# A change to a kernel

A Trainium2 kernel in Tile. Each change is traced through the code before it is run; then its result is given, and at the end why.

## The inputs

From the reference program:

~~~python
D_MODEL = 2048
BATCH = 1
SEQ = 256
DEPTH = 2
MIX_WIDTH = D_MODEL
HEAD_DIM = 128
Q_BLOCK = 128
SB_WIDTH = MIX_WIDTH // 2
SB_HEADS = SB_WIDTH // HEAD_DIM
SC_WIDTH = MIX_WIDTH - SB_WIDTH
SC_GROUPS = SC_WIDTH // HEAD_DIM
CONV_WIDTH = 3
CHUNK = 128
SG_WIDTH = MIX_WIDTH // 2
SG_GROUP_DIM = 128
SG_GROUPS = SG_WIDTH // SG_GROUP_DIM
FOX_WIDTH = MIX_WIDTH - SG_WIDTH
FOX_HEADS = FOX_WIDTH // HEAD_DIM
IN_AB = 3 * SB_WIDTH + 3 * SC_WIDTH
IN_CD = 2 * SG_WIDTH + 3 * FOX_WIDTH + FOX_HEADS
D_FF = 5632
EPS = 1e-6
kernel_name = "hybrid_stickbreak_shortconv_chunkgmlp_fox_block"
_drawn_inputs = setup_inputs
def setup_inputs(seed: int = 0) -> dict:
    key = jax.random.key(seed)
    ks = iter(jax.random.split(key, 32))
    f32 = jnp.float32
    def w(shape, fan_in):
        return jax.random.normal(next(ks), shape, f32) * (fan_in ** -0.5)
    def gain(n):
        return 1.0 + 0.02 * jax.random.normal(next(ks), (n,), f32)
    inp = {}
    inp["x"] = jax.random.normal(next(ks), (BATCH, SEQ, D_MODEL), f32)
    inp["l0_mix_norm_g"] = gain(D_MODEL)
    inp["l0_w_in"] = w((D_MODEL, IN_AB), D_MODEL)
    inp["l0_sc_conv_w"] = w((CONV_WIDTH, SC_WIDTH), CONV_WIDTH)
    inp["l0_w_out"] = w((MIX_WIDTH, D_MODEL), MIX_WIDTH)
    inp["l0_ffn_norm_g"] = gain(D_MODEL)
    inp["l0_ffn_up"] = w((D_MODEL, 2 * D_FF), D_MODEL)
    inp["l0_ffn_conv_w"] = w((CONV_WIDTH, 2 * D_FF), CONV_WIDTH)
    inp["l0_ffn_down"] = w((D_FF, D_MODEL), D_FF)
    inp["l1_mix_norm_g"] = gain(D_MODEL)
    inp["l1_w_in"] = w((D_MODEL, IN_CD), D_MODEL)
    inp["l1_fox_b_f"] = 1.0 + 0.5 * jax.random.normal(next(ks), (FOX_HEADS,), f32)
    inp["l1_sg_w"] = w((SG_GROUPS, CHUNK, CHUNK), CHUNK)
    inp["l1_sg_b"] = 1.0 + 0.1 * jax.random.normal(next(ks), (SG_GROUPS, CHUNK), f32)
    inp["l1_sg_norm_g"] = gain(SG_WIDTH)
    inp["l1_w_out"] = w((MIX_WIDTH, D_MODEL), MIX_WIDTH)
    inp["l1_ffn_norm_g"] = gain(D_MODEL)
    inp["l1_ffn_up"] = w((D_MODEL, 2 * D_FF), D_MODEL)
    inp["l1_ffn_conv_w"] = w((CONV_WIDTH, 2 * D_FF), CONV_WIDTH)
    inp["l1_ffn_down"] = w((D_FF, D_MODEL), D_FF)
    inp["final_norm_g"] = gain(D_MODEL)
    return inp
def setup_inputs(seed=0):
    import zlib
    import numpy as np
    out = dict(_drawn_inputs(seed))
    spreads = {}
    factors = {'l0_ffn_norm_g': 4.036,
     'l1_mix_norm_g': 4.796,
     'l1_sg_norm_g': 72.167,
     'l1_ffn_norm_g': 23.494,
     'final_norm_g': 23.655,
     'l1_sg_b': 2.948,
     'l1_fox_b_f': 2.993}
    for name, (base, spread) in spreads.items():
        noise = np.random.default_rng([zlib.crc32(name.encode()), seed]).standard_normal(out[name].shape)
        drawn = base * np.exp(spread * noise) if base else spread * noise
        out[name] = __import__('jax').numpy.asarray(drawn.astype(out[name].dtype))
    for name, factor in factors.items():
        out[name] = (out[name] * factor).astype(out[name].dtype)
    return out
~~~

## The kernel

This version passes the check below.

~~~python
import math
from collections import deque
from contextlib import ExitStack
import concourse.bass as bass
import concourse.tile as tile
from concourse import mybir
from concourse._compat import with_exitstack
F32 = mybir.dt.float32
F32R = mybir.dt.float32r
BF16 = mybir.dt.bfloat16
AF = mybir.ActivationFunctionType
ALU = mybir.AluOpType
AX = mybir.AxisListType
P = 128
T = 256
D = 2048
KD = D // P
DFF = 5632
HD = 128
NEG = -3.0e38
EPS = 1e-6
QSCALE = HD ** -0.5
GELU_C = math.sqrt(2.0 / math.pi)
RAW_BUFS = 5
HI_BUFS = 4
LO_BUFS = 4
ACT_BUFS = 18
T1_BUFS = 20
T2_BUFS = 4
MM_BUFS = 5
AT_BUFS = 3
HP = 400
START = [("x", 0), ("w", 0), ("x", 1), ("w", 1), ("x", 2), ("w", 2), ("x", 3), ("w", 3)]
@with_exitstack
def trunk(
    ctx: ExitStack,
    tc: tile.TileContext,
    x,
    l0_mix_norm_g,
    l0_w_in,
    l0_sc_conv_w,
    l0_w_out,
    l0_ffn_norm_g,
    l0_ffn_up,
    l0_ffn_conv_w,
    l0_ffn_down,
    l1_mix_norm_g,
    l1_w_in,
    l1_fox_b_f,
    l1_sg_w,
    l1_sg_b,
    l1_sg_norm_g,
    l1_w_out,
    l1_ffn_norm_g,
    l1_ffn_up,
    l1_ffn_conv_w,
    l1_ffn_down,
    final_norm_g,
    out,
):
    nc = tc.nc
    cp = ctx.enter_context(tc.tile_pool(name="cp", bufs=1))
    rawp = ctx.enter_context(tc.tile_pool(name="rawp", bufs=RAW_BUFS))
    hip = ctx.enter_context(tc.tile_pool(name="hip", bufs=HI_BUFS))
    lop = ctx.enter_context(tc.tile_pool(name="lop", bufs=LO_BUFS))
    actp = ctx.enter_context(tc.tile_pool(name="actp", bufs=ACT_BUFS))
    t1p = ctx.enter_context(tc.tile_pool(name="t1p", bufs=T1_BUFS))
    t2p = ctx.enter_context(tc.tile_pool(name="t2p", bufs=T2_BUFS))
    smp = ctx.enter_context(tc.tile_pool(name="smp", bufs=8))
    mmp = ctx.enter_context(tc.tile_pool(name="mmp", bufs=MM_BUFS, space=bass.MemoryType.PSUM))
    atp = ctx.enter_context(tc.tile_pool(name="atp", bufs=AT_BUFS, space=bass.MemoryType.PSUM))
    uid = [0]
    def nm(s):
        uid[0] += 1
        return f"{s}_{uid[0]}"
    def t1(s="t"):
        return t1p.tile([P, T], F32, tag="t1", name=nm(s))
    def t2(s="u"):
        return t2p.tile([P, 768], F32, tag="t2", name=nm(s))
    def at(s="at"):
        return atp.tile([P, 512], F32, tag="at", name=nm(s))
    def small(w=1):
        return smp.tile([P, 8], F32, tag="sm", name=nm("sm"))[:, :w]
    ident = cp.tile([P, P], F32, name="ident")
    nc.gpsimd.memset(ident, 1.0)
    nc.gpsimd.affine_select(out=ident, in_=ident, pattern=[[-1, P]], compare_op=ALU.is_equal,
                            fill=0.0, base=0, channel_multiplier=1)
    ones = cp.tile([P, P], F32, name="ones")
    nc.gpsimd.memset(ones, 1.0)
    nc.scalar.activation(small(2), ones[:, :2], AF.Sqrt)
    nones = cp.tile([P, P], F32, name="nones")
    nc.gpsimd.memset(nones, -1.0)
    ntri = cp.tile([P, P], F32, name="ntri")
    nc.gpsimd.affine_select(out=ntri, in_=nones, pattern=[[-1, P]], compare_op=ALU.is_ge,
                            fill=0.0, base=0, channel_multiplier=1)
    ntri_r = cp.tile([P, P], F32R, name="ntri_r")
    nc.vector.tensor_copy(ntri_r, ntri)
    nones_r = cp.tile([P, P], F32R, name="nones_r")
    nc.vector.tensor_copy(nones_r, nones)
    idb = cp.tile([P, P], BF16, name="idb")
    nc.vector.tensor_copy(idb, ident)
    m01 = cp.tile([P, P], F32, name="m01")
    nc.gpsimd.affine_select(out=m01, in_=ones, pattern=[[1, P]], compare_op=ALU.is_gt,
                            fill=0.0, base=0, channel_multiplier=-1)
    zb = cp.tile([P, P], BF16, name="zb")
    nc.gpsimd.memset(zb, 0.0)
    sb_neg = cp.tile([P, P], BF16, name="sb_neg")
    nc.gpsimd.affine_select(out=sb_neg, in_=zb, pattern=[[1, P]], compare_op=ALU.is_gt,
                            fill=NEG, base=0, channel_multiplier=-1)
    fx_neg = cp.tile([P, P], BF16, name="fx_neg")
    nc.gpsimd.affine_select(out=fx_neg, in_=zb, pattern=[[-1, P]], compare_op=ALU.is_ge,
                            fill=NEG, base=0, channel_multiplier=1)
    g0row = cp.tile([KD, P], F32, name="g0row")
    nc.scalar.dma_start(g0row, l0_mix_norm_g.rearrange("(r p) -> r p", p=P))
    NV = 4 * KD + 8 + 24
    vrow = cp.tile([NV, P], F32, name="vrow")
    g0 = cp.tile([P, KD], F32, name="g0")
    vec = cp.tile([P, NV], F32, name="vec")
    def gcol(i, kt):
        if i == 0:
            return g0[:, kt:kt + 1]
        return vec[:, (i - 1) * KD + kt:(i - 1) * KD + kt + 1]
    def sgn(g):
        return vec[:, 4 * KD + g:4 * KD + g + 1]
    def scw(k, g):
        c = 4 * KD + 8 + k * 8 + g
        return vec[:, c:c + 1]
    waiting, active, limit = deque(), [], [1]
    def tick():
        while waiting and len(active) < limit[0]:
            active.append(waiting.popleft())
        for t in list(active):
            if next(t, 0) == 0:
                active.remove(t)
    def drain():
        while waiting or active:
            tick()
    def rsqrt_of(dst, ss, scale, mk):
        v = mk()
        nc.vector.tensor_scalar(out=v, in0=ss, scalar1=scale[0], scalar2=scale[1], op0=ALU.mult, op1=ALU.add)
        s = mk()
        nc.scalar.activation(s, v, AF.Sqrt)
        r = mk()
        nc.vector.reciprocal(r, s)
        nc.vector.tensor_mul(s, r, r)
        nc.vector.tensor_mul(s, s, v)
        nc.vector.tensor_scalar(out=s, in0=s, scalar1=-0.5, scalar2=1.5, op0=ALU.mult, op1=ALU.add)
        nc.vector.tensor_mul(dst, r, s)
    res = [cp.tile([P, T], F32, tag=f"res{k}", name=f"res{k}") for k in range(KD)]
    sq = cp.tile([P, T], F32, name="sq")
    rstd = cp.tile([P, T], F32, name="rstd")
    rtok = cp.tile([P, 2], F32, name="rtok")
    xg = [None] * KD
    def square(kt):
        sqt = sq if kt == 0 else t1("sqt")
        nc.scalar.activation(sqt, res[kt], AF.Square)
        if kt:
            nc.vector.tensor_add(sq, sq, sqt)
    def make_xg(src, kt, i):
        xg[kt] = cp.tile([P, 2, T], F32R, tag=f"xg{kt}", name=nm("xg"))
        nc.scalar.activation(xg[kt][:, 0, :], src, AF.Copy, scale=gcol(i, kt))
        nc.vector.scalar_tensor_tensor(out=xg[kt][:, 1, :], in0=src, scalar=gcol(i, kt),
                                       in1=xg[kt][:, 0, :].bitcast(F32), op0=ALU.mult, op1=ALU.subtract)
    def norm_task(delay, tokens):
        for _ in range(delay):
            yield 1
        ps = at("ss")
        nc.tensor.matmul(ps[:, :T], lhsT=ones, rhs=sq, start=True, stop=True)
        rsqrt_of(rstd, ps[:, :T], (1.0 / D, EPS), lambda: t1("rs"))
        if tokens:
            for b in range(2):
                d = t1("dg")[:, :P]
                nc.vector.scalar_tensor_tensor(out=d, in0=rstd[:, b * P:(b + 1) * P], scalar=1.0, in1=ident,
                                               op0=ALU.mult, op1=ALU.mult, accum_out=rtok[:, b:b + 1])
    def load(w, r0, col0, halves=False):
        raw = rawp.tile([P, 4, 512], F32, tag="raw", name=nm("raw"))
        src = w[r0:r0 + 512, col0:col0 + 512].rearrange("(k p) n -> p k n", p=P)
        if halves:
            step = 1 if halves == 2 else 2
            for k in range(0, 4, step):
                nc.sync.dma_start(raw[:, k:k + step], src[:, k:k + step])
        else:
            nc.sync.dma_start(raw, src)
        return raw
    def split(rawv, shape=(2, 512), parts=1):
        hi = hip.tile([P, *shape], F32R, tag="hi", name=nm("hi"))
        lo = lop.tile([P, *shape], F32R, tag="lo", name=nm("lo"))
        step = shape[0] // parts
        for i in range(0, shape[0], step):
            c = slice(i, i + step)
            nc.scalar.copy(hi[:, c], rawv[:, c])
            nc.vector.tensor_tensor(out=lo[:, c], in0=rawv[:, c], in1=hi[:, c].bitcast(F32), op=ALU.subtract)
        return hi, lo
    def mm2(ps, hi, lo, a, start, stop):
        nc.tensor.matmul(ps, lhsT=hi, rhs=a.rearrange("p s t -> p (s t)"), start=start, stop=False)
        nc.tensor.matmul(ps[:, :T], lhsT=lo, rhs=a[:, 0, :], start=False, stop=stop)
    def new_ps():
        return mmp.tile([P, 512], F32, tag="mm", name=nm("mm"))
    early = []
    def gemm(w, row0, col0, acts, order=None, pre=None):
        nj = len(acts) // 4
        order = order or list(range(nj))
        pss = [new_ps() for _ in range(4)]
        for j in order:
            if pre and j == 0:
                pre(0)
            by_row = pre is not None and j < 3
            raw = early[j] if pre else load(w, row0 + j * 512, col0)
            for h in range(2):
                if by_row:
                    hi, lo = split(raw[:, 2 * h:2 * h + 2, :], parts=2 if j == 0 else 1)
                    ns, ks = range(4), range(2)
                else:
                    hi, lo = split(raw[:, :, h * 256:(h + 1) * 256], (4, 256))
                    ns, ks = range(2), range(4)
                for n in ns:
                    for k in ks:
                        m, kt = (n, j * 4 + 2 * h + k) if by_row else (2 * h + n, j * 4 + k)
                        mm2(pss[m], hi[:, k, n * P:(n + 1) * P], lo[:, k, n * P:(n + 1) * P],
                            acts[kt], kt == order[0] * 4, kt == order[-1] * 4 + 3)
                tick()
                if pre and h == 0 and j < 3:
                    pre(j + 1)
        return pss
    def gemm_tok(w, col0):
        pss = [new_ps() for _ in range(2)]
        for j in range(4):
            raw = load(w, j * 512, col0)
            for h in range(2):
                hi, lo = split(raw[:, 2 * h:2 * h + 2, :])
                for k in range(2):
                    kt = j * 4 + h * 2 + k
                    for b in range(2):
                        ah = xg[kt][:, 0, b * P:(b + 1) * P]
                        al = xg[kt][:, 1, b * P:(b + 1) * P]
                        nc.tensor.matmul(pss[b], lhsT=ah, rhs=hi[:, k, :], start=(kt == 0), stop=False)
                        nc.tensor.matmul(pss[b], lhsT=ah, rhs=lo[:, k, :], start=False, stop=False)
                        nc.tensor.matmul(pss[b], lhsT=al, rhs=hi[:, k, :], start=False, stop=(kt == KD - 1))
                tick()
        outs = []
        for b in range(2):
            y = actp.tile([P, 512], F32, tag="act", name=nm("vt"))
            nc.scalar.activation(y, pss[b], AF.Copy, scale=rtok[:, b:b + 1])
            outs.append(y)
        return outs
    def split_act(src):
        a = actp.tile([P, 2, T], F32R, tag="act", name=nm("act"))
        nc.scalar.copy(a[:, 0, :], src)
        nc.vector.tensor_tensor(out=a[:, 1, :], in0=src, in1=a[:, 0, :].bitcast(F32), op=ALU.subtract)
        return a
    def evac(ps, scale=None):
        y = t1("y")
        with tc.high_priority(offset=HP):
            nc.scalar.copy(y, ps[:, T:])
            nc.vector.tensor_tensor(out=y, in0=ps[:, :T], in1=y, op=ALU.add)
        if scale is None:
            nc.vector.tensor_mul(y, y, rstd)
        else:
            nc.vector.scalar_tensor_tensor(out=y, in0=y, scalar=scale, in1=rstd, op0=ALU.mult, op1=ALU.mult)
        return y
    def proj(w, col0, scale=None, pre=None):
        return [evac(ps, scale) for ps in gemm(w, 0, col0, xg, pre=pre)]
    def conv3(y, wc):
        a = t1("cv")
        nc.scalar.activation(a, y, AF.Copy, scale=wc(2))
        nc.vector.scalar_tensor_tensor(out=a[:, 1:], in0=y[:, :T - 1], scalar=wc(1), in1=a[:, 1:],
                                       op0=ALU.mult, op1=ALU.add)
        nc.vector.scalar_tensor_tensor(out=a[:, 2:], in0=y[:, :T - 2], scalar=wc(0), in1=a[:, 2:],
                                       op0=ALU.mult, op1=ALU.add)
        return a
    def add_res(w, row0, acts, done=None, order=None):
        for g in range(4):
            pss = gemm(w, row0, g * 512, acts, order)
            for n, ps in enumerate(pss):
                kt = g * 4 + n
                with tc.high_priority(offset=HP):
                    nc.vector.tensor_add(res[kt], ps[:, :T], res[kt])
                    nc.vector.tensor_add(res[kt], ps[:, T:], res[kt])
                if done:
                    done(kt)
    def to_norm(i):
        def done(kt):
            make_xg(res[kt], kt, i)
            square(kt)
        return done
    def attend(pA, pB, v, h):
        po = at("po")
        nc.tensor.matmul(po[:, :T], lhsT=v[0][:, h * P:(h + 1) * P], rhs=pA, start=True, stop=False)
        nc.tensor.matmul(po[:, P:T], lhsT=v[1][:, h * P:(h + 1) * P], rhs=pB, start=False, stop=True)
        a = actp.tile([P, 2, T], F32R, tag="act", name=nm("act"))
        nc.scalar.copy(a[:, 0, :], po[:, :T])
        nc.vector.tensor_tensor(out=a[:, 1, :], in0=po[:, :T], in1=a[:, 0, :].bitcast(F32), op=ALU.subtract)
        return a
    mm = nc.tensor.matmul
    def stick(dst, idx, qs, ks, v, h0):
        zA, zB = at("zA"), at("zB")
        A = zA.rearrange("p (h t) -> p h t", h=2)
        B = zB[:, :T].rearrange("p (h t) -> p h t", h=2)
        zB = zB[:, :T]
        flags = dict(skip_group_check=True)
        for i in range(2):
            mm(A[:, i, :], lhsT=ks[h0 + i][:, :P], rhs=qs[h0 + i], start=(i == 0), stop=True, **flags)
            mm(B[:, i, :], lhsT=ks[h0 + i][:, P:T], rhs=qs[h0 + i][:, P:T], start=(i == 0), stop=True, **flags)
        e, sp = t2("e"), t2("sp")
        mask = m01.unsqueeze(1).to_broadcast([P, 2, P])
        for z, c in ((zA, slice(0, 512)), (zB, slice(512, 768))):
            nc.scalar.activation(e[:, c], z, AF.Abs)
            nc.scalar.activation(e[:, c], e[:, c], AF.Exp, scale=-1.0)
            nc.scalar.activation(e[:, c], e[:, c], AF.Ln, bias=ones[:, 0:1])
            nc.vector.scalar_tensor_tensor(out=sp[:, c], in0=z, scalar=0.0, in1=e[:, c], op0=ALU.max, op1=ALU.add)
        spA = sp[:, :512].rearrange("p (h t) -> p h t", h=2)
        spB = sp[:, 512:].rearrange("p (h t) -> p h t", h=2)
        nc.vector.tensor_mul(spA[:, :, :P], spA[:, :, :P], mask)
        nc.vector.tensor_mul(spB, spB, mask)
        parts = []
        for c in (slice(0, 512), slice(512, 768)):
            hi = actp.tile([P, 512], F32R, tag="act", name=nm("sh"))[:, :c.stop - c.start]
            lo = actp.tile([P, 512], F32R, tag="act", name=nm("sl"))[:, :c.stop - c.start]
            nc.scalar.copy(hi, sp[:, c])
            nc.vector.tensor_tensor(out=lo, in0=sp[:, c], in1=hi.bitcast(F32), op=ALU.subtract)
            parts.append((hi, lo))
        yield 1
        yield 1
        yield 1
        yield 1
        for x_ in parts[0]:
            mm(zA, lhsT=ntri_r, rhs=x_, start=False, stop=False, **flags)
        for x_ in parts[1]:
            mm(A[:, :, P:], lhsT=nones_r, rhs=x_, start=False, stop=False, **flags)
            mm(zB, lhsT=ntri_r, rhs=x_, start=False, stop=False, **flags)
        for i in range(2):
            mm(A[:, i, :P], lhsT=idb, rhs=sb_neg, start=False, stop=True, **flags)
            mm(B[:, i, :], lhsT=idb, rhs=sb_neg, start=False, stop=True, **flags)
        nc.scalar.activation(e[:, :512], zA, AF.Exp)
        nc.scalar.activation(e[:, 512:], zB, AF.Exp)
        yield 1
        yield 1
        for i in range(2):
            dst[idx + i] = attend(e[:, i * T:(i + 1) * T], e[:, 512 + i * P:512 + (i + 1) * P], v, h0 + i)
            yield 1
    xr = x.rearrange("(b p) d -> p b d", p=P)
    xcs = [[], [], [], []]
    for what, j in START:
        if what == "w":
            early.append(load(l0_w_in, j * 512, 0, 2 if j == 0 else j < 3))
            continue
        for b in range(2):
            t = actp.tile([P, 512], F32, tag="act", name=nm("xin"))
            nc.sync.dma_start(t, xr[:, b, j * 512:(j + 1) * 512])
            xcs[j].append(t)
    def bring_x(j):
        xc = xcs[j]
        if j == 0:
            pv = at("pv")
            nc.tensor.transpose(pv[:, :KD], g0row, ident[:KD, :KD])
            nc.vector.tensor_copy(g0, pv[:, :KD])
        for k in range(4):
            kt = j * 4 + k
            px = at("px")
            for b in range(2):
                nc.tensor.transpose(px[:, b * P:(b + 1) * P], xc[b][:, k * P:(k + 1) * P], ident)
            make_xg(px[:, :T], kt, 0)
            if k % 2:
                nc.scalar.copy(res[kt], px[:, :T])
            else:
                nc.vector.tensor_copy(res[kt], px[:, :T])
        token_squares(j, xc)
        if j == 3:
            active.append(first_norm())
    sst = cp.tile([P, 2, 4], F32, name="sst")
    def token_squares(j, xc):
        for b in range(2):
            junk = actp.tile([P, 512], F32, tag="act", name=nm("junk"))
            nc.scalar.activation(junk, xc[b], AF.Square, accum_out=sst[:, b, j:j + 1])
    def first_norm():
        yield 1
        ss = small(2)
        nc.vector.tensor_reduce(out=ss, in_=sst, axis=AX.X, op=ALU.add)
        rsqrt_of(rtok, ss, (1.0 / D, EPS), lambda: small(2))
        yield 1
        ps = at("ss")
        for b in range(2):
            d = t1("dg")[:, :P]
            nc.vector.tensor_scalar(out=d, in0=ident, scalar1=rtok[:, b:b + 1], scalar2=None, op0=ALU.mult)
            nc.tensor.matmul(ps[:, b * P:(b + 1) * P], lhsT=ones, rhs=d, start=(b == 0), stop=True,
                             skip_group_check=True)
        nc.scalar.copy(rstd, ps[:, :T])
        yield 1
    def vectors():
        for i, g in enumerate([l0_ffn_norm_g, l1_mix_norm_g, l1_ffn_norm_g, final_norm_g]):
            nc.scalar.dma_start(vrow[i * KD:(i + 1) * KD, :], g.rearrange("(r p) -> r p", p=P))
        nc.scalar.dma_start(vrow[4 * KD:4 * KD + 8, :], l1_sg_norm_g.rearrange("(r p) -> r p", p=P))
        nc.scalar.dma_start(vrow[4 * KD + 8:NV, :], l0_sc_conv_w.rearrange("k (r p) -> (k r) p", p=P))
        yield 1
        yield 1
        yield 1
        pv = at("pv")
        nc.tensor.transpose(pv[:, :NV], vrow, ident[:NV, :NV])
        nc.vector.tensor_copy(vec, pv[:, :NV])
    mix = [None] * KD
    for g in range(2):
        qs = proj(l0_w_in, g * 512, QSCALE, pre=bring_x if g == 0 else None)
        if g == 0:
            waiting.append(vectors())
        ks = proj(l0_w_in, 1024 + g * 512)
        v = gemm_tok(l0_w_in, 2048 + g * 512)
        if g == 0:
            nc.scalar.activation(small(2), rstd[:, :2], AF.Ln)
        for h in (0, 2):
            waiting.append(stick(mix, g * 4 + h, qs, ks, v, h))
    for g in range(2):
        gc = proj(l0_w_in, 4096 + g * 512)
        hin = proj(l0_w_in, 5120 + g * 512)
        cvs = []
        for n in range(4):
            nc.vector.tensor_mul(hin[n], hin[n], gc[n])
            cvs.append(conv3(hin[n], lambda k: scw(k, g * 4 + n)))
        gb = proj(l0_w_in, 3072 + g * 512)
        for n in range(4):
            nc.vector.tensor_mul(cvs[n], cvs[n], gb[n])
            mix[8 + g * 4 + n] = split_act(cvs[n])
    drain()
    add_res(l0_w_out, 0, mix, to_norm(1))
    active.append(norm_task(3, False))
    NF = DFF // P
    def conv_weights(cw, conv_w):
        rows = []
        for k in range(3):
            row = t1p.tile([P, T], F32, tag="t1", name=nm("cwr"))[:2 * NF, :P]
            nc.scalar.dma_start(row, conv_w[k].rearrange("(r p) -> r p", p=P))
            rows.append(row)
        yield 1
        yield 1
        for k in range(3):
            pt = at("cwt")
            nc.tensor.transpose(pt[:, :2 * NF], rows[k], ident[:2 * NF, :2 * NF])
            nc.scalar.copy(cw[:, k, :], pt[:, :2 * NF])
    def ffn(w_up, conv_w, w_down, done, before=lambda: None):
        cw = cp.tile([P, 3, 2 * NF], F32, tag="cw", name=nm("cw"))
        active.append(conv_weights(cw, conv_w))
        mid = {}
        def up(gi):
            sg = []
            for n, y in enumerate(proj(w_up, gi * 512)):
                c = gi * 4 + n
                a = conv3(y, lambda k: cw[:, k, c:c + 1])
                nc.scalar.activation(a, a, AF.Silu)
                sg.append(a)
            for n, y in enumerate(proj(w_up, DFF + gi * 512)):
                c = gi * 4 + n
                a = conv3(y, lambda k: cw[:, k, NF + c:NF + c + 1])
                nc.vector.tensor_mul(a, a, sg[n])
                mid[c] = split_act(a)
        chunks = [[0, 1], [2, 3], [4, 5], [6, 7], [8, 9, 10]]
        def down(ci):
            ch = chunks[ci]
            k0 = ch[0] * 4
            add_res(w_down, k0 * P, [mid[k0 + i] for i in range(4 * len(ch))],
                    done if ci == len(chunks) - 1 else None)
        for ci, ch in enumerate(chunks):
            for i, gi in enumerate(ch):
                up(gi)
                if ci > 0 and i == 1:
                    if ci == len(chunks) - 1:
                        before()
                    down(ci - 1)
        down(len(chunks) - 1)
    wT = cp.tile([P, 8, P], F32, name="wT")
    sgb = cp.tile([P, 8, P], F32, name="sgb")
    fb = cp.tile([8, 1], F32, name="fb")
    late = {}
    limit[0] = 2
    def bring_gates():
        fraw = rawp.tile([P, 4, 512], F32, tag="raw", name="fraw")
        fr = fraw.rearrange("p a (b c) -> p (a b) c", c=P)
        nc.vector.tensor_scalar(out=fr, in0=rstd[:, :P].unsqueeze(1).to_broadcast([P, KD, P]), scalar1=0.0,
                                scalar2=None, op0=ALU.mult)
        nc.scalar.dma_start(fr[:, :, :8], l1_w_in[:, 5120:5128].rearrange("(k p) n -> p k n", p=P))
        nc.scalar.dma_start(fb, l1_fox_b_f.rearrange("(p o) -> p o", o=1))
        late["fr"] = fr
    ffn(l0_ffn_up, l0_ffn_conv_w, l0_ffn_down, to_norm(2), bring_gates)
    active.append(norm_task(3, True))
    def gate_weights():
        sgw = rawp.tile([P, 4, 512], F32, tag="raw", name="sgw")
        sgr = sgw.rearrange("p a b -> p (a b)")
        nc.vector.tensor_copy(sgr[:, :8], rstd[:, :8])
        nc.scalar.dma_start(sgr[:, :1024].rearrange("p (g s) -> p g s", g=8), l1_sg_w.rearrange("g t s -> t g s"))
        nc.scalar.dma_start(sgb, bass.AP(tensor=l1_sg_b.tensor, offset=l1_sg_b.offset,
                                         ap=[[0, P], [P, 8], [1, P]]))
        yield 1
        yield 1
        for g4 in range(2):
            pt = at("wt")
            for g in range(4):
                nc.tensor.transpose(pt[:, g * P:(g + 1) * P], sgr[:, (g4 * 4 + g) * P:(g4 * 4 + g + 1) * P], ident)
            w4 = wT[:, g4 * 4:g4 * 4 + 4, :]
            nc.scalar.copy(w4, pt.rearrange("p (g t) -> p g t", g=4))
            nc.gpsimd.affine_select(out=w4, in_=w4, pattern=[[0, 4], [1, P]], compare_op=ALU.is_ge,
                                    fill=0.0, base=0, channel_multiplier=-1)
            yield 1
    Lc = cp.tile([P, T], F32R, name="Lc")
    Rc = cp.tile([P, T], F32R, name="Rc")
    hsel = cp.tile([P, 8], F32, name="hsel")
    def forget():
        fr = late["fr"]
        for _ in range(8):
            yield 1
        pf = at("pf")
        for j in range(2):
            hl = hip.tile([P, 8, P], F32R, tag="hi", name=nm("fw"))
            fj = fr[:, j * 8:(j + 1) * 8, :]
            nc.scalar.copy(hl, fj)
            nc.vector.tensor_tensor(out=hl[:, :, 32:40], in0=fj[:, :, :8], in1=hl[:, :, :8].bitcast(F32),
                                    op=ALU.subtract)
            for k in range(8):
                kt = j * 8 + k
                nc.tensor.matmul(pf, lhsT=hl[:, k, :], rhs=xg[kt].rearrange("p s t -> p (s t)"),
                                 start=(kt == 0), stop=(kt == KD - 1))
            yield 1
        ft = t1("ft")[:8, :]
        nc.scalar.copy(ft, pf[32:40, :T])
        nc.vector.tensor_tensor(out=ft, in0=pf[:8, T:], in1=ft, op=ALU.add)
        nc.vector.tensor_tensor(out=ft, in0=pf[:8, :T], in1=ft, op=ALU.add)
        nc.vector.tensor_tensor(out=ft, in0=ft, in1=rstd[:8, :], op=ALU.mult)
        nc.vector.tensor_scalar(out=ft, in0=ft, scalar1=fb, scalar2=None, op0=ALU.add)
        fe = t1("fe")[:8, :]
        nc.scalar.activation(small(2), rstd[:, :2], AF.Ln)
        nc.scalar.activation(fe, ft, AF.Abs)
        nc.scalar.activation(fe, fe, AF.Exp, scale=-1.0)
        nc.scalar.activation(fe, fe, AF.Ln, bias=ones[:8, 0:1])
        nc.vector.scalar_tensor_tensor(out=ft, in0=ft, scalar=0.0, in1=fe, op0=ALU.min, op1=ALU.subtract)
        nc.gpsimd.memset(fe, 0.0)
        cT = t1("cT")[:8, :]
        nc.vector.tensor_tensor_scan(out=cT, data0=ft, data1=fe, initial=0.0, op0=ALU.add, op1=ALU.add)
        nc.gpsimd.memset(Lc.bitcast(F32), 1.0)
        nc.gpsimd.memset(Rc.bitcast(F32), 1.0)
        nc.scalar.copy(Lc[0:8, :], cT)
        ch = Lc[0:8, :].bitcast(F32)
        nc.vector.tensor_tensor(out=Lc[32:40, :], in0=cT, in1=ch, op=ALU.subtract)
        nc.scalar.activation(Rc[64:72, :], cT, AF.Copy, scale=-1.0)
        nc.vector.tensor_tensor(out=Rc[96:104, :], in0=ch, in1=cT, op=ALU.subtract)
        nc.vector.tensor_add(hsel, ident[:, 0:8], ident[:, 32:40])
        nc.vector.tensor_add(hsel, hsel, ident[:, 64:72])
        nc.vector.tensor_add(hsel, hsel, ident[:, 96:104])
    def fox(dst, idx, hh, qT, kT, v, h):
        L = t1p.tile([P, T], F32R, tag="t1", name=nm("L"))
        nc.scalar.activation(L, Lc.bitcast(F32), AF.Copy, scale=hsel[:, hh:hh + 1])
        yield 1
        s = at("s")
        A, B = s[:, 0:T], s[:, T:384]
        mm(A, lhsT=qT[:, P:T], rhs=kT, start=True, stop=False, skip_group_check=True)
        mm(B, lhsT=qT[:, :P], rhs=kT[:, :P], start=False, stop=False, skip_group_check=True)
        mm(A, lhsT=L[:, P:T], rhs=Rc, start=False, stop=False, skip_group_check=True)
        mm(B, lhsT=L[:, :P], rhs=Rc[:, :P], start=False, stop=False, skip_group_check=True)
        mm(A[:, P:T], lhsT=idb, rhs=fx_neg, start=False, stop=True, skip_group_check=True)
        mm(B, lhsT=idb, rhs=fx_neg, start=False, stop=True, skip_group_check=True)
        m = small(2)
        nc.vector.tensor_reduce(out=m[:, 0:1], in_=A, axis=AX.X, op=ALU.max)
        nc.vector.tensor_reduce(out=m[:, 1:2], in_=B, axis=AX.X, op=ALU.max)
        nm_ = small(2)
        nc.vector.tensor_scalar(out=nm_, in0=m, scalar1=-1.0, scalar2=None, op0=ALU.mult)
        p = t2("p")[:, :384]
        rs = small(2)
        nc.scalar.activation(p[:, :T], A, AF.Exp, bias=nm_[:, 0:1], accum_out=rs[:, 0:1])
        nc.scalar.activation(p[:, T:384], B, AF.Exp, bias=nm_[:, 1:2], accum_out=rs[:, 1:2])
        ri = small(2)
        nc.vector.reciprocal(ri, rs)
        nc.vector.tensor_scalar(out=p[:, :T], in0=p[:, :T], scalar1=ri[:, 0:1], scalar2=None, op0=ALU.mult)
        nc.vector.tensor_scalar(out=p[:, T:384], in0=p[:, T:384], scalar1=ri[:, 1:2], scalar2=None, op0=ALU.mult)
        yield 1
        yield 1
        yield 1
        pt = at("ptr")
        nc.tensor.transpose(pt[:, :P], p[:, T:384], ident)
        nc.tensor.transpose(pt[:, P:T], p[:, :P], ident)
        nc.tensor.transpose(pt[:, T:384], p[:, P:T], ident)
        pT = t2("pT")[:, :384]
        nc.vector.tensor_copy(pT, pt[:, :384])
        yield 1
        dst[idx] = attend(pT[:, :T], pT[:, T:384], v, h)
    def gelu2(y, a):
        nc.scalar.activation(a, y, AF.Square)
        nc.vector.tensor_scalar(out=a, in0=a, scalar1=0.044715, scalar2=1.0, op0=ALU.mult, op1=ALU.add)
        nc.vector.tensor_mul(a, a, y)
        nc.scalar.activation(a, a, AF.Tanh, scale=GELU_C)
        nc.vector.scalar_tensor_tensor(out=a, in0=a, scalar=1.0, in1=y, op0=ALU.add, op1=ALU.mult)
    mix = [None] * KD
    active.append(gate_weights())
    active.append(forget())
    vtok = {}
    mv = cp.tile([P, 2, 2], F32, name="mv")
    lr = cp.tile([P, 2], F32, name="lr")
    st = cp.tile([P, 2, 2, 6], F32, name="st")
    def vnorm():
        for b in range(2):
            nc.vector.bn_aggr(out=mv[:, b, :], in_=st[:, b])
        rsqrt_of(lr, mv[:, :, 1], (1.0, 4.0 * EPS), lambda: small(2))
        for b in range(2):
            for g in range(2):
                nc.vector.tensor_scalar(out=vtok[b, g], in0=vtok[b, g], scalar1=mv[:, b, 0:1],
                                        scalar2=lr[:, b:b + 1], op0=ALU.subtract, op1=ALU.mult)
    for g in range(2):
        qs = proj(l1_w_in, 2048 + g * 512, QSCALE)
        ks = proj(l1_w_in, 3072 + g * 512)
        v = gemm_tok(l1_w_in, 4096 + g * 512)
        for h in range(4):
            waiting.append(fox(mix, 8 + g * 4 + h, g * 4 + h, qs[h], ks[h], v, h))
    for g in range(2):
        vs = gemm_tok(l1_w_in, 1024 + g * 512)
        for b in range(2):
            o = actp.tile([P, 512], F32, tag="act", name=nm("gv"))
            vtok[b, g] = o
            gelu2(vs[b], o)
            nc.vector.bn_stats(out=st[:, b, g, :], in_=o)
    vnorm()
    for g in range(2):
        us = proj(l1_w_in, g * 512)
        for n in range(4):
            c = g * 4 + n
            gu = t1("gu")
            gelu2(us[n], gu)
            def mixer(c=c, gu=gu):
                pm = at("pm")
                for b in range(2):
                    nc.tensor.matmul(pm[:, b * P:(b + 1) * P], lhsT=vtok[b, c // 4][:, c % 4 * P:(c % 4 + 1) * P], rhs=wT[:, c, :],
                                     start=(b == 0), stop=True, skip_group_check=True)
                y = t1("cy")
                for b in range(2):
                    nc.vector.scalar_tensor_tensor(out=y[:, b * P:(b + 1) * P], in0=pm[:, b * P:(b + 1) * P],
                                                   scalar=sgn(c), in1=sgb[:, c, :], op0=ALU.mult, op1=ALU.add)
                nc.vector.scalar_tensor_tensor(out=y, in0=y, scalar=0.5, in1=gu, op0=ALU.mult, op1=ALU.mult)
                return split_act(y)
            mix[c] = mixer()
    drain()
    add_res(l1_w_out, 0, mix, to_norm(3), [2, 3, 0, 1])
    active.append(norm_task(3, False))
    outs = {}
    def final(kt):
        if kt == 8:
            nc.scalar.activation(small(2), sq[:, :2], AF.Sqrt)
        square(kt)
        c, n = divmod(kt, 4)
        if n == 0:
            for b in range(2):
                outs[c, b] = at("fo")
        y = t1("fy")
        nc.scalar.activation(y, res[kt], AF.Copy, scale=gcol(4, kt))
        for b in range(2):
            nc.tensor.transpose(outs[c, b][:, n * P:(n + 1) * P], y[:, b * P:(b + 1) * P], ident)
        if n == 3 and c < 3:
            for b in range(2):
                o = actp.tile([P, 512], F32, tag="act", name=nm("o"))
                nc.scalar.copy(o, outs[c, b])
                outs[c, b] = o
    ffn(l1_ffn_up, l1_ffn_conv_w, l1_ffn_down, final)
    pr = at("pr")
    for b in range(2):
        nc.tensor.matmul(pr[:, b:b + 1], lhsT=sq[:, b * P:(b + 1) * P], rhs=ones[:, 0:1],
                         start=(b == 0), stop=True, skip_group_check=True)
    rt = small(2)
    rsqrt_of(rt, pr[:, :2], (1.0 / D, EPS), lambda: small(2))
    outr = out.rearrange("(b p) d -> p b d", p=P)
    for c in range(4):
        for b in range(2):
            o = outs[c, b]
            d = o if c < 3 else actp.tile([P, 512], F32, tag="act", name=nm("o"))
            if b == 0:
                nc.vector.tensor_scalar(out=d, in0=o, scalar1=rt[:, b:b + 1], scalar2=None, op0=ALU.mult)
            else:
                nc.scalar.activation(d, o, AF.Copy, scale=rt[:, b:b + 1])
            (nc.sync if b == 0 else nc.scalar).dma_start(outr[:, b, c * 512:(c + 1) * 512], d)
_INS = [
    "x", "l0_mix_norm_g", "l0_w_in", "l0_sc_conv_w", "l0_w_out", "l0_ffn_norm_g", "l0_ffn_up",
    "l0_ffn_conv_w", "l0_ffn_down", "l1_mix_norm_g", "l1_w_in", "l1_fox_b_f", "l1_sg_w", "l1_sg_b",
    "l1_sg_norm_g", "l1_w_out", "l1_ffn_norm_g", "l1_ffn_up", "l1_ffn_conv_w", "l1_ffn_down",
    "final_norm_g",
]
def kernel(**inputs):
    import numpy as _np
    import concourse.bacc as _bacc
    from concourse.bass_utils import run_bass_kernel_spmd as _run
    nc = _bacc.Bacc("TRN2", target_bir_lowering=False, num_devices=1)
    arrays, args = {}, []
    for name in _INS:
        a = _np.ascontiguousarray(inputs[name])
        if name == "x":
            a = a.reshape(T, D)
        arrays[f"in_{name}_dram"] = a
        args.append(nc.dram_tensor(f"in_{name}_dram", a.shape, mybir.dt.from_np(a.dtype), kind="ExternalInput").ap())
    args.append(nc.dram_tensor("out_0_dram", (T, D), F32, kind="ExternalOutput").ap())
    with tile.TileContext(nc, schedule_with_timeline_sim=True) as tc:
        trunk(tc, *args)
    r = _run(nc, [arrays], core_ids=[0])
    return r.results[0]["out_0_dram"].reshape(1, T, D)
~~~

## The check

Each version is built for the chip and then run in the instruction-level simulator with its race detector on. The run must end, and the outputs must be finite and agree with the reference within bounds. A version can fail by a data race, a semaphore race, a deadlock, NaN or inf, wrong values, a read of memory that it has not written, or a refusal by the build. The simulator fills memory that was never written with NaN and refuses most reads of bytes that still belong to an earlier tile. Tile gives a tile its slot at its first write; tiles of one tag take their slots in the order in which the code first writes them, while other ready work may be reordered; a deadlock over slots is found when the kernel is built. The race detector takes semaphore waits and drains, with what follows from them, as order. Queue order serves between TensorE's matmuls and transposes, except in the row-tile case below; on another engine it does not order a compute instruction's write after an earlier compute instruction's read, whatever the distance. It also counts as data races, when nothing orders them, two engines on one PSUM bank and 32-partition quadrant, reads included; two matmuls from different row tiles of one tiling mode into one bank and quadrant; and two Pool instructions in which different Q7 cores both read or both write the same 16 partitions, the cores being counted from each operand's start partition. A wait on an engine's compute instruction covers its earlier compute instructions. Most reads of SBUF or PSUM bytes last written under another tensor's name are refused, padding included.

## Change 1, to the kernel above

~~~diff
--- before.py
+++ after.py
@@ -635,10 +635,14 @@
     add_res(l1_w_out, 0, mix, to_norm(3), [2, 3, 0, 1])
     active.append(norm_task(3, False))
     outs = {}
+    sq_last = cp.tile([P, T], F32, name="sq_last")
     def final(kt):
         if kt == 8:
             nc.scalar.activation(small(2), sq[:, :2], AF.Sqrt)
-        square(kt)
+        if kt < KD - 1:
+            square(kt)
+        else:
+            nc.scalar.activation(sq_last, res[kt], AF.Square)
         c, n = divmod(kt, 4)
         if n == 0:
             for b in range(2):
@@ -654,9 +658,10 @@
                 outs[c, b] = o
     ffn(l1_ffn_up, l1_ffn_conv_w, l1_ffn_down, final)
     pr = at("pr")
-    for b in range(2):
-        nc.tensor.matmul(pr[:, b:b + 1], lhsT=sq[:, b * P:(b + 1) * P], rhs=ones[:, 0:1],
-                         start=(b == 0), stop=True, skip_group_check=True)
+    for i, part in enumerate((sq, sq_last)):
+        for b in range(2):
+            nc.tensor.matmul(pr[:, b:b + 1], lhsT=part[:, b * P:(b + 1) * P], rhs=ones[:, 0:1],
+                             start=(i == 0 and b == 0), stop=(i == 1), skip_group_check=True)
     rt = small(2)
     rsqrt_of(rt, pr[:, :2], (1.0 / D, EPS), lambda: small(2))
     outr = out.rearrange("(b p) d -> p b d", p=P)
~~~

### Trace

1. Hunks in order.
 - Hunk 1a adds `sq_last = cp.tile([P, T], F32, name="sq_last")`: a new tile under a new name in pool `cp` (bufs=1), 256 × 4 = 1024 bytes per partition.
 - Hunk 1b alters `final(kt)`: for kt 0..14 `square(kt)` stays. For kt 15 a ScalarE Square writes `sq_last`, and neither a `t1` tile nor a VectorE add is made.
 - Hunk 2 alters the tail: four matmuls instead of two into `pr[:, 0:2]`, a tile of tag `at` (PSUM, one bank), reading `sq` then `sq_last`, with new start and stop conditions.

2. `final` by hand. `add_res` calls `done(kt)` in order 0..15 in the last `down`. At kt = 0, `square` writes `sq` directly. At kt = 7 it takes a `t1` tile and adds it to `sq`. At kt = 8, `activation(small(2), sq[:, :2], AF.Sqrt)` reads a `sq` that was written at kt 0. At kt = 14 the last add lands in `sq`. At kt = 15, `KD - 1` = 15, so the else branch runs and writes all 256 columns of `sq_last` from `res[15]`. Thus `sq` holds the squares of tiles 0..14 and `sq_last` those of tile 15, and no tile is lost or counted twice.

3. Is `sq` still correct for the other norms? `to_norm` calls `square` unchanged for every kt, and `norm_task` reads `sq` only for those. The last `norm_task(3, False)` is active when the second `ffn` begins and advances on each `tick()`. Its matmul reads `sq` long before `final(0)` overwrites it, and Tile tracks that write after the read. `final` is used by the last `ffn` alone, so no norm task ever needs `sq_last`.

4. PSUM bits in `pr`. M = 128 (lhsT has 128 columns) and N = 1.
 - (i=0, b=0): start=True. It clears the bits of the whole bank over four quadrants and writes column 0.
 - (0,1): start=False. Column 1's bit is clear, so it overwrites and sets the bit.
 - (1,0): start=False. Column 0's bit is set, so it accumulates the `sq_last` sum for tokens 0..127.
 - (1,1): start=False. Column 1's bit is set, so it accumulates for tokens 128..255.

 Could a second start clear column 0? `start=(i == 0 and b == 0)` is true once only. By the Trainium skill's PSUM page a matmul without `first_mm` adds where the bit is set and overwrites where it is clear, which gives the full sum of 16 tiles. The stop flag has no effect on hardware, and `skip_group_check=True` covers the interleaving of the two columns. The values agree with the reference up to rounding.

5. Operands and order. `part[:, b*P:(b+1)*P]` is [128,128] F32 in SBUF and `ones[:, 0:1]` is [128,1] F32, the same kinds as in the old matmul. The ScalarE activation reads SBUF and writes SBUF in F32. `sq_last` is fully written under its own name before the matmuls, and the dependency ScalarE to TensorE receives a semaphore from Tile. `rsqrt_of` reads `pr[:, :2]` on VectorE after all four matmuls. No second engine touches that bank unordered.

6. Slots. `pr` takes an `at` slot as before. At that time `outs[3, 0]` and `outs[3, 1]` still hold two of the three `at` slots, because c = 3 is not copied out, and `pr` takes the third. One fewer `t1` tile is requested. No new wait arises on a rotating tag, and so no slot cycle.

7. Space: does another 1024 bytes fit? All pools are entered on `ctx` and stay open together, so the total can be formed, in bytes per partition. The rotating pools are:
 - rawp: 5 × 8192 = 40960
 - hip: 4 × 4096 = 16384
 - lop: 4 × 4096 = 16384
 - actp: 18 × 2048 = 36864
 - t1p: 20 × 1024 = 20480
 - t2p: 4 × 3072 = 12288
 - smp: 8 × 32 = 256

 Their sum is 143616.

8. Pool `cp` before the change:
 - `ident`, `ones`, `nones`, `ntri`, `ntri_r`, `nones_r`, `m01`: 7 × 512 = 3584
 - `idb`, `zb`, `sb_neg`, `fx_neg`: 4 × 256 = 1024
 - `g0row`, `vrow`: 1024 (fewer partitions still reserve the bytes on all)
 - `g0` 64, `vec` 96 × 4 = 384
 - `res`: 16 × 1024 = 16384
 - `sq`, `rstd`: 2048
 - `xg`: 16 × 2048 = 32768
 - `cw`, one tag: 3 × 88 × 4 = 1056
 - `wT`, `sgb`: 8192
 - `Lc`, `Rc`: 2048
 - `rtok` 8, `sst` 32, `fb` 4, `hsel` 32, `mv` 16, `lr` 8, `st` 96: 196 raw, or 288 when each is rounded up to 32

 The sum is 68576 + 196 = 68772 raw, or 68864 rounded.

9. Totals. Before: 143616 + 68772 = 212388 raw, or 212480 rounded. The Trainium skill's SBUF page gives 224 KiB active less 16 KiB of DMA descriptor scratch, about 208 KiB, which is 212992 bytes. The original fits with 512 bytes to spare (604 raw). After: 213504 rounded, or 213412 raw, which is over by 512 or 420 bytes. Either rounding overflows.

10. Could `sq_last` share space? Its name is new, no `tag=` ties it to an existing slot, and `cp` has bufs=1, so the default tag gives it a slot of its own. Tiles such as `g0row` or `vrow` that are finished by then belong to other tags and give nothing back. The `t1` tile saved at kt = 15 does not shrink `t1p`, whose 20 slots are fixed. The page's limit is stated as approximate, so the exact reserve in the builder is the one uncertainty. A reserve smaller by half a KiB would admit the tile.

11. Weighing. The arithmetic of the split sum, the bits, the order and the operands all hold. The sole fault is 1024 bytes added where about 512 were free. It is met first, at allocation, and on every schedule. The forecast is that the build refuses the kernel for lack of SBUF space.

Verdict before the run: the build refuses it (chance of passing: 10 in 100).

### Result

The version was refused by the build.

~~~text
ValueError: Not enough space for pool "t2p" with 12 kb per partition, max_allocated=0 in MemoryType.SB. There was 11.59375 kb per partition left
  Pool allocated at kernel.py:68
  line 697, in kernel: trunk(tc, *args)
~~~

## Trying a fix

Steps 7 to 9 found this fault: `sq_last` adds 1 KiB to `cp`. The message shows pool `t2p` needing 12 kb with 11.59375 left, 416 bytes short, and `smp` still needs 256. The repair can hold these squares in an existing slot; tag `t1` frees one here.

~~~diff
--- before.py
+++ after.py
@@ -636,5 +636,5 @@
     active.append(norm_task(3, False))
     outs = {}
-    sq_last = cp.tile([P, T], F32, name="sq_last")
+    sq_parts = [sq]
     def final(kt):
         if kt == 8:
@@ -643,5 +643,6 @@
             square(kt)
         else:
-            nc.scalar.activation(sq_last, res[kt], AF.Square)
+            sq_parts.append(t1("sqt"))
+            nc.scalar.activation(sq_parts[1], res[kt], AF.Square)
         c, n = divmod(kt, 4)
         if n == 0:
@@ -659,5 +660,5 @@
     ffn(l1_ffn_up, l1_ffn_conv_w, l1_ffn_down, final)
     pr = at("pr")
-    for i, part in enumerate((sq, sq_last)):
+    for i, part in enumerate(sq_parts):
         for b in range(2):
             nc.tensor.matmul(pr[:, b:b + 1], lhsT=part[:, b * P:(b + 1) * P], rhs=ones[:, 0:1],
~~~

Pool `cp` returns to its passing size, and `t1p` keeps its 20 slots. The `t1` tile is the one that `square(15)` took before; it now lives until the last two matmuls. Only `fy` of kt 15 takes a `t1` slot after it, so no slot cycle follows. The split sum keeps one start and sums all 16 tiles. The remaining risk is a fault in the four matmuls that the refusal hid, which is small. Chance of passing: 94 in 100.

The patched version passed the check.

The pass confirms that the new 1 KiB tile was the fault and that the split sum with its four matmuls is right; the patched version was not run on a chip. The patch cures the fault and keeps the whole change, at the price of one `t1` slot held until the last matmuls. "`smp` still needs 256" rests on an order of placement that is not printed. `rstd`, dead by kt 15, could also hold the squares.

## Why change 1 failed

The fault is space. A new name without `tag=` in a `bufs=1` pool reserves a slot of its own. Every SBUF pool is opened with `ctx.enter_context` and none closes before the end, so all of them count together against the roughly 208 KiB that the Trainium skill's SBUF page gives. `t2p` is only the pool that finds too little room; its own size did not change. Before the change, the squares of kt 15 went through a `t1` slot that is reserved anyway.

On a chip. The build refuses this version, so no program exists and nothing reaches a chip.

The trace in hindsight. Steps 7 to 9 decided it, by adding all pools in bytes, and the pool and `cp` sums recount correctly. Step 9's "over by 512 or 420 bytes" is false against the message: the lack is 416 bytes, or 672 if `smp` was still to be placed. Its "512 bytes to spare (604 raw)" falls with it: 1024 − 416 = 608, or 352 in that other case. The printed text does not show which order applies. The build's refusal settles step 10's doubt about the reserve. Step 10's half a KiB rests on step 9's count, and would be too little if `smp` was still to be placed. The patched version supports steps 2 to 5, since it keeps the same split sum and matmul flags.

To carry over. When a change adds a tag (by default, a tile under a new name), a larger tile or another buffer to an SBUF pool in a nearly full kernel, add up every open SBUF pool in bytes, because the refusal may name a different pool from the one that grew.
